# A change to a kernel

A Trainium2 kernel in Tile for eight cores. Each change is traced through the code before it is run; then its result is given, and at the end why.

## The inputs

From the reference program:

~~~python
D_MODEL = 2048
BATCH = 1
SEQ = 256
DEPTH = 1
D_MIX = D_MODEL
GM_GROUPS = 8
GM_DIM = 128
GM_WIDTH = GM_GROUPS * GM_DIM
CHUNK = 128
NA_HEADS = 16
HEAD_DIM = 64
NA_WIDTH = NA_HEADS * HEAD_DIM
IN_WIDTH = 2 * GM_WIDTH + 3 * NA_WIDTH
GRID_W = 64
NA_ROWS = 8
NA_COLS = 16
N_KEYS = 128
N_EXPERTS = N_KEYS * N_KEYS
PEER_HEADS = 8
PEER_QDIM = 256
PEER_QHALF = PEER_QDIM // 2
PEER_TOPK = 16
PEER_CHUNK = 128
ALPHA = (2.0 * DEPTH) ** 0.25
BETA = (8.0 * DEPTH) ** -0.25
LN_EPS = 1e-5
kernel_name = "hymba_gmlp_natten_peer_deepnorm"
_first_inputs = setup_float32
_narrow_inputs = setup_float32
~~~

The reference program's inputs, by name, type and shape, before any split over the cores:

~~~text
x: bfloat16 [1, 256, 2048]
w_in: bfloat16 [1, 2048, 5120]
b_in: bfloat16 [1, 5120]
v_norm_g: bfloat16 [1, 1024]
v_norm_b: bfloat16 [1, 1024]
w_spatial: bfloat16 [1, 8, 128, 128]
b_spatial: bfloat16 [1, 8, 128]
rpb: bfloat16 [1, 16, 15, 31]
w_out: bfloat16 [1, 2048, 2048]
b_out: bfloat16 [1, 2048]
ln1_g: bfloat16 [1, 2048]
ln1_b: bfloat16 [1, 2048]
peer_wq: bfloat16 [1, 2048, 2048]
peer_subkeys: bfloat16 [1, 8, 2, 128, 128]
peer_u: bfloat16 [1, 16384, 2048]
peer_v: bfloat16 [1, 16384, 2048]
ln2_g: bfloat16 [1, 2048]
ln2_b: bfloat16 [1, 2048]
~~~

## The kernel

This version passes the check below. Parts that the changes do not touch are left out, as marked.

~~~python
import ml_dtypes
import numpy as np
import concourse.bass as bass
from concourse import mybir
ALL = ("core_a", "core_b", "hbm")
ALPHA = 2.0 ** 0.25
EPS = 1e-5
BF = mybir.dt.bfloat16
F32 = mybir.dt.float32
I32 = mybir.dt.int32
OP = mybir.AluOpType
AF = mybir.ActivationFunctionType
GROUPS = [list(range(8))]
KB = 1024
def input_shard_spec():
    return {
        "w_spatial": (None, ALL, None, None),
        "b_spatial": (None, ALL, None),
        "v_norm_g": (None, ALL),
        "v_norm_b": (None, ALL),
        "rpb": (None, ALL, None, None),
        "w_out": (None, None, ALL),
# ... lines 23 to 27 left out
    }
def _window_mask():
    col = np.arange(64)
    start = np.clip(col - 8, 0, 48)
    kcol = np.arange(64)[None, :]
    inside = (kcol >= start[:, None]) & (kcol < start[:, None] + 16)
    m = np.where(inside, 0.0, -1e30).astype(np.float32)
    return np.concatenate([m[::-1], m[::-1]], axis=0)
def _codes():
    c = [b for b in range(16)] + [16 + b for b in range(8)]
    c += [a * 16 + b for a in (2, 3) for b in range(5)]
    c += [a * 16 + b for a in (4, 5, 6, 7) for b in range(3)]
    c += [a * 16 for a in range(8, 16)]
    return np.array(c, dtype=np.int32)
def kernel(tc, ins, outs):
    nc = tc.nc
    out = outs[0]
    V, A, G, T, S = nc.vector, nc.scalar, nc.gpsimd, nc.tensor, nc.sync
    codes = _codes()
    NC_ = len(codes)
# ... lines 48 to 61 left out
    with tc.sbuf_pool(name="sb", bufs=1) as sb, tc.psum_pool(name="ps", bufs=1) as ps:
        def at(kb, shape, dt=BF, name=None):
            return sb.tile(shape, dt, name=name, tag=name, offset=int(round(kb * KB)))
        def bank_a(shape, dt=F32, name="pa"):
            return ps.tile(shape, dt, name=name, tag="a", bufs=4)
        def bank_b(shape, dt=F32, name="pb"):
            return ps.tile(shape, dt, name=name, tag="b", bufs=4)
        def bc(ap, axis, shape):
            return ap.unsqueeze(axis).to_broadcast(shape)
        E0 = 64
# ... lines 72 to 77 left out
        ident2 = at(c0, [128, 2, 128], name="ident2")
        ident = ident2[:, 0, :]
        iota_bf = ident2[:, 1, :]
        pr = at(c0 + 0.5, [128, 3, 32], F32, name="pr")
        stg8 = at(c0 + 0.875, [128, 8, 12], F32, name="stg8")
        sm = at(c0 + 1.25, [128, 64], F32, name="sm")
# ... lines 84 to 92 left out
        skT = at(115, [128, 2, 128], F32, name="skT")
        xs = at(46, [128, 2, 256], name="xs")
        zr = at(c1 + 2.8125, [128, 8, 4, 16], name="zr")
        zT = at(56, [128, 2, 256], name="zT")
        zo = at(55, [128, 2, 256], name="zo")
        zsq = at(53, [128, 2, 256], F32, name="zsq")
        xTo = at(47, [128, 2, 256], name="xTo")
        sts = at(57, [128, 2, 2], F32, name="sts")
        stz = at(c0 + 1.5, [128, 8, 4], F32, name="stz")
        dg = at(148, [128, 2, 2, 128], F32, name="dg")
        ones32 = at(63, [128, 128], F32, name="ones32")
        brow = at(57.25, [1, 5, 128], name="brow")
        ones1 = at(58.5, [1, 256], name="ones1")
        onesf = at(59, [128, 128], name="onesf")
        rows = at(59.25, [32, 128], name="rows")
        rowv = at(62.25, [4, 128], name="rowv")
        lnV = at(62.75, [128, 4], F32, name="lnV")
        bsrow = at(59.5, [1, 128], name="bsrow")
        bor = at(59.75, [1, 256], name="bor")
        wsn = at(60.25, [128, 128], name="wsn")
        wsT = at(60.5, [128, 128], name="wsT")
        Cc = at(60.75, [128, 128], F32, name="Cc")
        bsb = at(61.25, [128, 128], F32, name="bsb")
        skn = at(61.75, [128, 2, 128], name="skn")
        qP = at(51, [128, 2, 256], name="qP")
# ... lines 118 to 121 left out
        xT = at(E0 + 28, [128, 16, 256], name="xT")
        wo = at(E0 + 36, [128, 16, 256], name="wo")
        mixg = [at(E0 + 44 + 4 * i, [128, 8, 256], name=f"mixg{i}") for i in range(2)]
        uT = at(m0, [128, 256], name="uT")
        kT = at(m0 + 1, [128, 256], name="kT")
        vg = at(m0 + 1.5, [128, 2, 128], F32, name="vg")
        vhat = at(m0 + 2.5, [128, 2, 128], name="vhat")
        vpad = at(m0 + 3, [128, 2, 2, 128], name="vpad")
        bias6 = at(m0 + 4, [128, 2, 6, 64], name="bias6")
        bm = at(m0 + 5.5, [128, 2, 6, 64], name="bm")
        PT = at(m0 + 9, [128, 2, 2, 256], name="PT")
        mixT = at(m0 + 11, [128, 2, 256], name="mixT")
        svs = at(52, [128, 256], F32, name="svs")
        pbuf4 = [at(48 + 0.5 * i, [128, 256], name=f"pbuf{i}") for i in range(4)]
        wq = at(140, [128, 16, 256], name="wq")
        gz = at(164, [128, 16, 258], name="gz")
        gzv = gz[:].rearrange("p (r j) c -> p j r c", j=2)
        W = at(172.5, [128, 16, 256], name="W")
        Gr = at(180.5, [128, 8, 16, 32], name="Gr")
        with tc.manual_schedule(engines={mybir.EngineType.PE, mybir.EngineType.SP, mybir.EngineType.DVE, mybir.EngineType.Activation, mybir.EngineType.Pool}):
            def after(inst, *froms):
                for f in froms:
                    tc.add_manual_dep(inst.ins, f.ins.name, mybir.DependencyInfo(mybir.DependencyClass.Sync, mybir.DependencyReason.DATA), reason="gate")
            S.dma_start(out=ident2[:].rearrange("p a b -> p (a b)"), in_=cb_d[:, 0:256])
            S.dma_start(out=xn[0][:], in_=ins["x"][0, 0:128, :])
            S.dma_start(out=xn[1][:], in_=ins["x"][0, 128:256, :])
            pid = S.partition_id()
            w_in = ins["w_in"][0].rearrange("(k p) (s c) -> p k s c", p=128, s=5)
            def w_load(s):
                S.dma_start(out=win[s][:], in_=w_in[:, :, s, bass.ds(pid * 128, 128)])
            w_load(2)
            b_in = ins["b_in"].rearrange("o (s c) -> o s c", s=5)
            S.dma_start(out=brow[:], in_=b_in[:, :, bass.ds(pid * 128, 128)])
            w_load(3)
            S.dma_start(out=cbt[:], in_=cb_d[:, 256:448])
            rp = ins["rpb"]
            for half, d0 in ((0, 5), (1, 4)):
                for h in range(2):
                    src = bass.AP(rp, h * 465 + d0 * 31 - 48, [[1, 64], [31, 6], [1, 64]])
                    S.dma_start(out=bias6[64 * half:64 * half + 64, h, :, :], in_=src)
            w_load(1)
            w_load(4)
            S.dma_start(out=rowv[0:1, :], in_=ins["v_norm_g"][0:1, :])
            S.dma_start(out=rowv[1:2, :], in_=ins["v_norm_b"][0:1, :])
            S.dma_start(out=rowv[2:4, :], in_=ins["ln1_g"][0, bass.ds(pid * 256, 256)].rearrange("(j c) -> j c", j=2))
            S.dma_start(out=bsrow[:], in_=ins["b_spatial"][0])
            S.dma_start(out=wsn[:], in_=ins["w_spatial"][0, 0])
            w_load(0)
            S.dma_start(out=xs[:], in_=ins["x"][0].rearrange("(a p) d -> p a d", p=128)[:, :, bass.ds(pid * 256, 256)])
            S.dma_start(out=bor[:], in_=ins["b_out"][0:1, :])
            S.dma_start(out=skn[:], in_=ins["peer_subkeys"][0, 0].rearrange("h n k -> n h k"))
            S.dma_start(out=rows[0:16, :], in_=ins["ln1_g"][0].rearrange("(k c) -> k c", k=16))
            S.dma_start(out=rows[16:32, :], in_=ins["ln1_b"][0].rearrange("(k c) -> k c", k=16))
            UT, UN, VT = [], [], {}
            ubase = (84, 88, 128, 132, 64, 68)
            def u_load(n, *gates):
                un = at(ubase[n % 6], [128, 2048], name=f"un{n}")
                UN.append(un)
                after(S.dma_start(out=un[:], in_=ins["peer_u"][0, n * 128:(n + 1) * 128, :]), *gates)
            def u_transpose(n, engines):
                ut = at(4 * n, [128, 16, 128], name=f"ut{n}")
                UT.append(ut)
                for half in range(2):
                    tp = bank_b([128, 8, 128], BF, name="tpu")
                    for kk in range(8):
                        k = 8 * half + kk
                        T.transpose(tp[:, kk, :], UN[n][:, k * 128:(k + 1) * 128], ident)
                    if engines[half] == "v":
                        V.tensor_copy(ut[:, 8 * half:8 * half + 8, :], tp[:])
                    else:
                        A.copy(ut[:, 8 * half:8 * half + 8, :], tp[:])
            def v_load(n, *gates):
                vt = at(E0 + 4 * n, [128, 2048], name=f"v{n}")
                VT[n] = vt
                after(S.dma_start(out=vt[:], in_=ins["peer_v"][0, n * 128:(n + 1) * 128, :]), *gates)
            G.memset(onesf[:], 1.0)
            G.memset(ones1[:], 1.0)
            G.memset(ones32[:], 1.0)
            V.tensor_copy(identf, ident)
            G.memset(expo[:], -0.5)
            G.memset(vpad[:], 0.0)
            G.memset(qP[:], 0.0)
            with tc.collective(
                replica_groups=GROUPS,
                shared_outs=[stg8[:], mixg[0][:], mixg[1][:], gzv[:, 0, :, 0:256], gzv[:, 1, :, 0:256], stz[:], zr[:], pr[:], Gr[:]],
                sems=9,
            ) as cc:
                warm = bank_a([128, 128], name="warm")
                for _ in range(20):
                    T.matmul(warm[:], onesf[:], onesf[:], start=True, stop=True)
                tps = [bank_b([128, 4, 256], BF, name="tp") for _ in range(4)]
                for a in range(2):
                    for k in range(16):
                        T.transpose(tps[k // 4][:, k % 4, a * 128:(a + 1) * 128], xn[a][:, k * 128:(k + 1) * 128], ident)
                for j in range(4):
                    if j % 2 == 0:
                        V.tensor_copy(xT[:, 4 * j:4 * j + 4, :], tps[j][:])
                    else:
                        A.copy(xT[:, 4 * j:4 * j + 4, :], tps[j][:])
                def proj_t(s, name):
                    p = bank_a([128, 256], name=name)
                    for k in range(16):
                        T.matmul(p[:], win[s][:, k, :], xT[:, k, :], start=(k == 0), stop=False)
                    T.matmul(p[:], brow[0:1, s, :], ones1[:], start=False, stop=True)
                    return p
                def proj_n(s, name):
                    p = bank_a([128, 2, 128], name=name)
                    for a in range(2):
                        for k in range(16):
                            T.matmul(p[:, a, :], xT[:, k, a * 128:(a + 1) * 128], win[s][:, k, :], start=(k == 0), stop=False)
                        T.matmul(p[:, a, :], ones1[0:1, 0:128], brow[0:1, s, :], start=False, stop=True)
                    return p
# ... lines 234 to 243 left out
                for i in range(4):
                    a, h = divmod(i, 2)
                    pS = bank_a([128, 256], name="pS")
                    pSs.append(pS)
                    sl = 2 if a == 0 else 0
                    T.matmul(pS[:], qP[:, h, a * 128:(a + 1) * 128], kT[:], start=True, stop=False)
                    T.matmul(pS[:], flip, bm[:, h, sl:sl + 4, :].rearrange("p i c -> p (i c)"), start=False, stop=True)
                for i in range(4):
                    V.tensor_reduce(am[:, i:i + 1], pSs[i][:], axis=mybir.AxisListType.X, op=OP.max, negate=True)
                    A.activation(pbuf4[i][:], pSs[i][:], AF.Exp, bias=am[:, i:i + 1], accum_out=am[:, 4 + i:5 + i])
                for i in range(4):
# ... lines 255 to 258 left out
                for a in range(2):
                    V.bn_stats(stv[:, a, :], vg[:, a, :])
                cc.remote_dma_broadcast_einops(stg8[:], stv[:].rearrange("p a s -> p (a s)"), remote_sem=cc.sems[0], repeat="R p f -> S p R f")
                cc.wait_inc(cc.sems[0], 16, acquire=[stg8[:]])
                for h in range(2):
                    tp = bank_b([128, 2, 256], BF, name="tpp")
                    for kt in range(2):
                        for a in range(2):
                            T.transpose(tp[:, kt, a * 128:(a + 1) * 128], pbuf4[2 * a + h][:, kt * 128:(kt + 1) * 128], ident)
                    gate = V.tensor_copy(PT[:, h], tp[:])
                tp = bank_b([128, 4], BF, name="tpr")
                T.transpose(tp[:], rowv[:], ident[0:4, 0:4])
                V.tensor_copy(lnV[:], tp[:])
                tp = bank_b([128, 128], BF, name="tpw")
                T.transpose(tp[:], wsn[:], ident)
                V.tensor_copy(wsT[:], tp[:])
                after(S.dma_start(out=wo[:], in_=ins["w_out"][0].rearrange("(k p) c -> p k c", p=128)), gate)
                pva = proj_n(4, "pva")
                for h in range(2):
                    A.copy(vpad[:, :, h, 64 * h:64 * h + 64], pva[:, :, 64 * h:64 * h + 64])
                pu = bank_a([128, 256], name="pu")
                psv = bank_b([128, 2, 128], name="psv")
                for k in range(16):
                    T.matmul(pu[:], win[0][:, k, :], xT[:, k, :], start=(k == 0), stop=False)
                    if k == 3:
                        pO = bank_a([128, 256], name="pO")
# ... lines 285 to 292 left out
                        V.tensor_copy(mixT[:, 1, :], pO[:])
                        cc.remote_dma_broadcast_einops(mixg[1][:], mixT[:, 1, :], remote_sem=cc.sems[1], repeat="R p f -> S p R f")
                        cc.wait_inc(cc.sems[1], 16, acquire=[mixg[1][:]])
                        prs = bank_b([128, 2, 128], name="prs")
                        T.matmul(prs[:, 0, :], onesf[:], wsT[:], start=True, stop=True)
                        T.matmul(prs[:, 1, :], ones1[0:1, 0:128], bsrow[:], start=True, stop=True)
                        for a in range(2):
                            V.tensor_scalar(vhat[:, a, :], vg[:, a, :], sm[:, 2 * a:2 * a + 1], sm[:, 6 + a:7 + a], op0=OP.subtract, op1=OP.mult)
                        V.tensor_copy(bsb[:], prs[:, 1, :])
                        V.scalar_tensor_tensor(Cc[:], prs[:, 0, :], lnV[:, 1:2], bsb[:], op0=OP.mult, op1=OP.add)
                    if k == 13:
                        for a in range(2):
                            T.matmul(psv[:, a, :], vhat[:, a, :], wsT[:], start=True, stop=True)
                T.matmul(pu[:], brow[0:1, 0, :], ones1[:], start=False, stop=True)
                A.activation(uT[:], pu[:], AF.Gelu)
                V.scalar_tensor_tensor(svs[:].rearrange("p (a c) -> p a c", a=2), psv[:], lnV[:, 0:1], bc(Cc[:], 1, [128, 2, 128]), op0=OP.mult, op1=OP.add)
                gate = V.tensor_tensor(mixT[:, 0, :], svs[:], uT[:], op=OP.mult)
                cc.remote_dma_broadcast_einops(mixg[0][:], mixT[:, 0, :], remote_sem=cc.sems[2], repeat="R p f -> S p R f")
                cc.wait_inc(cc.sems[2], 16, acquire=[mixg[0][:]])
                u_load(0, gate)
                u_load(1)
                tp = bank_b([128, 2, 256], BF, name="tpx")
                for j in range(2):
                    for a in range(2):
                        T.transpose(tp[:, j, a * 128:(a + 1) * 128], xs[:, a, j * 128:(j + 1) * 128], ident)
                A.copy(xTo[:], tp[:])
                tp = bank_b([128, 2, 16], BF, name="tpr")
                T.transpose(tp[:].rearrange("p s k -> p (s k)"), rows[:], ident[0:32, 0:32])
                A.copy(gz[:, :, 256:258].rearrange("p k s -> p s k"), tp[:])
                tp = bank_b([128, 2, 128], BF, name="tps")
                for f in range(2):
                    T.transpose(tp[:, f, :], skn[:, f, :], ident)
                A.copy(skT[:], tp[:])
                pzs = [bank_a([128, 256], name="pz") for _ in range(2)]
                for j in range(2):
                    T.matmul(pzs[j][:], bor[0:1, j * 128:(j + 1) * 128], ones1[:], start=True, stop=False)
                    for r in range(8):
                        T.matmul(pzs[j][:], wo[:, 8 + r, j * 128:(j + 1) * 128], mixg[1][:, r, :], start=False, stop=False)
                pst = bank_b([128, 2, 2], name="pst")
                for j in range(2):
                    for r in range(8):
                        T.matmul(pzs[j][:], wo[:, r, j * 128:(j + 1) * 128], mixg[0][:, r, :], start=False, stop=(r == 7))
                    V.scalar_tensor_tensor(zT[:, j, :], xTo[:, j, :], ALPHA, pzs[j][:], op0=OP.mult, op1=OP.add)
                    V.tensor_scalar(zo[:, j, :], zT[:, j, :], lnV[:, 2 + j:3 + j], None, op0=OP.mult)
                    A.activation(zsq[:, j, :], zT[:, j, :], AF.Square)
                    cc.remote_dma_broadcast_einops(gzv[:, j, :, 0:256], zo[:, j, :], remote_sem=cc.sems[3 + j], repeat="R p f -> S p R f")
                    cc.wait_inc(cc.sems[3 + j], 16, acquire=[gzv[:, j, :, 0:256]])
                u_transpose(0, "va")
                for a in range(2):
                    for j in range(2):
                        T.matmul(pst[:, a, 0:1], zT[:, j, a * 128:(a + 1) * 128], onesf[:, 0:1], start=(j == 0), stop=(j == 1))
                    for j in range(2):
                        T.matmul(pst[:, a, 1:2], zsq[:, j, a * 128:(a + 1) * 128], ones32[:, 0:1], start=(j == 0), stop=(j == 1))
                gate = V.tensor_scalar(sts[:], pst[:], 1.0 / 2048, None, op0=OP.mult)
                cc.remote_dma_broadcast_einops(stz[:], sts[:].rearrange("p a s -> p (a s)"), remote_sem=cc.sems[5], repeat="R p f -> S p R f")
                cc.wait_inc(cc.sems[5], 16, acquire=[stz[:]])
                after(S.dma_start(out=wq[:], in_=ins["peer_wq"][0].rearrange("(k p) c -> p k c", p=128)), gate)
                u_load(2)
                S.dma_start(out=cwt[:], in_=ci_d[:])
                for n in range(3, 8):
                    u_load(n)
                for n, m in zip(range(8, 16), (2, 3, 4, 7, 8, 9, 10, 11)):
                    u_load(n)
                    v_load(m)
                korder = [2 * r + j for j in range(2) for r in range(8)]
                S4 = sm[:, 8:12]
# ... lines 359 to 366 left out
                for a in range(2):
                    V.tensor_scalar(dg[:, 1, a, :], identf, sm[:, 16 + a:17 + a], None, op0=OP.mult)
                def spread():
                    for i, dst in enumerate((nmu, rsb)):
                        pb = bank_b([128, 256], name="pb")
                        T.matmul(pb[:], ones32[:], dg[:, i].rearrange("p a t -> p (a t)"), start=True, stop=True)
                        V.tensor_copy(dst[:], pb[:])
                gelu = []
                late = {9: 0, 10: 1, 11: 5, 12: 6, 13: 12, 14: 13, 15: 14}
                hc = [at(c1 + 3.875 + 0.03125 * i, [128, 2], F32, name=f"hc{i}") for i in range(3)]
                hs = [at(122 + i, [128, 256], F32, name=f"hs{i}") for i in range(2)]
                def hidden(n):
                    ph = bank_a([128, 258], name="ph")
                    for j, k in enumerate(korder):
                        T.matmul(ph[:], UT[n][:, k, :], gz[:, k, :], start=(j == 0), stop=(j == 15))
                    return ph
                def hidden_out(n, ph):
                    c, t = hc[n % 3], hs[n % 2]
                    V.tensor_copy(c[:], ph[:, 256:258])
                    V.scalar_tensor_tensor(t[:], nmu[:], c[:, 0:1], ph[:, 0:256], op0=OP.mult, op1=OP.add)
                    G.tensor_tensor(t[:], t[:], rsb[:], op=OP.mult)
                    gelu.append(A.activation(W[:, n, :], t[:], AF.Gelu, bias=c[:, 1:2]))
                    if n in late:
                        v_load(late[n], gelu[n])
                u_transpose(1, "aa")
                ph0 = hidden(0)
                ph1 = hidden(1)
                spread()
                hidden_out(0, ph0)
                hidden_out(1, ph1)
                cc.remote_dma_broadcast_einops(zr[:], zT[:].rearrange("p j (a t) -> p (j a) t", a=2), remote_sem=cc.sems[8], rearrange="R p q (S t) -> S p R q t")
                cc.wait_inc(cc.sems[8], 16, acquire=[zr[:]])
                t0 = 120
                qTs = at(t0, [128, 2, 256], F32, name="qTs")
                picks = at(112, [16, 3, 256], F32, name="picks")
                pqs = [bank_a([128, 258], name="pqs") for _ in range(2)]
                for f in range(2):
                    for j, k in enumerate(korder):
                        T.matmul(pqs[f][:], wq[:, k, f * 128:(f + 1) * 128], gz[:, k, :], start=(j == 0), stop=(j == 15))
                for f in range(2):
                    c = hc[2 - 2 * f]
                    V.tensor_copy(c[:], pqs[f][:, 256:258])
                    V.scalar_tensor_tensor(qTs[:, f, :], nmu[:], c[:, 0:1], pqs[f][:, 0:256], op0=OP.mult, op1=OP.add)
                    V.tensor_tensor(qTs[:, f, :], qTs[:, f, :], rsb[:], op=OP.mult)
                    V.tensor_scalar(qTs[:, f, :], qTs[:, f, :], c[:, 1:2], None, op0=OP.add)
                u_transpose(2, "va")
                u_transpose(3, "aa")
                pk3s = []
                def topk(a):
                    pss = bank_a([128, 2, 128], name="pss")
                    for f in range(2):
                        T.matmul(pss[:, f, :], qTs[:, f, a * 128:(a + 1) * 128], skT[:, f, :], start=True, stop=True)
                    b0 = 116 + 8 * a
                    ee = at(b0, [128, 2, 128], I32, name=f"ee{a}")
                    mr = at(b0 + 1, [128, 128], F32, name=f"mr{a}")
                    v16 = at(b0 + 1.5, [128, 2, 16], F32, name=f"v16{a}")
                    idx = at(b0 + 1.625, [128, 2, 16], I32, name=f"idx{a}")
                    idxf = at(b0 + 1.75, [128, 2, 16], BF, name=f"idxf{a}")
                    cand = at(b0 + 1.875, [128, 64], F32, name=f"cand{a}")
                    cnd2 = at(b0 + 2.125, [128, 64], F32, name=f"cnd2{a}")
                    c16 = at(b0 + 2.375, [128, 16], F32, name=f"c16{a}")
                    ab = at(b0 + 2.4375, [128, 2, 16], I32, name=f"ab{a}")
                    abf = at(b0 + 2.5625, [128, 2, 16], BF, name=f"abf{a}")
                    pk3 = at(b0 + 2.6875, [128, 3, 16], F32, name=f"pk3{a}")
                    ge = at(b0 + 2.875, [128, 24], F32, name=f"ge{a}")
                    eq = at(b0 + 3, [128, 2, 16, 16], BF, name=f"eq{a}")
                    V.scalar_tensor_tensor(ee[:], pss[:].bitcast(I32), -128, bc(iotai[:, 0:128], 1, [128, 2, 128]), op0=OP.bitwise_and, op1=OP.bitwise_or)
                    yield
# ... lines 435 to 481 left out
                    yield
                    pk3s.append(pk3)
                gens = [topk(a) for a in range(2)]
                for g in gens:
# ... lines 486 to 488 left out
                for n in range(2, 4):
                    phs.append(hidden(n))
                    u_transpose(2 + n, "aa")
                for i, _ in enumerate(zipped):
                    if i == 8:
                        hidden_out(2, phs[0])
                    if i == 20:
                        hidden_out(3, phs[1])
                for g in gens:
                    for _ in g:
                        pass
                ph4 = hidden(4)
                u_transpose(6, "aa")
                ph5 = hidden(5)
                for a in range(2):
                    pkp = bank_a([16, 3, 128], name="pkp")
                    for f in range(3):
                        T.transpose(pkp[:, f, :], pk3s[a][:, f, :], identf)
                    (V.tensor_copy, A.copy)[a](picks[:, :, a * 128:(a + 1) * 128], pkp[:])
                cc.remote_dma_broadcast_einops(pr[:], picks[:], remote_sem=cc.sems[6], rearrange="R k c (S t) -> S (R k) c t")
                cc.wait_inc(cc.sems[6], 16, acquire=[pr[:]])
                OH1 = at(148, [128, 32, 128], name="OH1")
                OH2 = at(156, [128, 32, 128], name="OH2")
                Gs = at(140, [128, 128, 32], name="Gs")
                def one_hots(b):
                    for t in range(4 * b, 4 * b + 4):
                        V.tensor_scalar(OH2[:, t, :], iota_bf, pr[:, 1, t:t + 1], None, op0=OP.is_equal)
                        V.tensor_scalar(OH1[:, t, :], iota_bf, pr[:, 0, t:t + 1], pr[:, 2, t:t + 1], op0=OP.is_equal, op1=OP.mult)
                def gates(b):
                    pg = bank_a([128, 4, 128], name="pg")
                    for i in range(4):
                        T.matmul(pg[:, i, :], OH2[:, 4 * b + i, :], OH1[:, 4 * b + i, :], start=True, stop=True)
                    A.copy(Gs[:, :, 4 * b:4 * b + 4].rearrange("p n t -> p t n"), pg[:])
                batches = {5: (0,), 6: (1, 2), 7: (3,), 8: (4, 5), 9: (6,), 10: (7,)}
                hidden_out(4, ph4)
                for n in range(5, 12):
                    hidden_out(n, ph5 if n == 5 else hidden(n))
                    u_transpose(2 + n, "aa")
                    for b in batches.get(n - 1, ()):
                        gates(b)
                    for b in batches.get(n, ()):
                        one_hots(b)
                cc.remote_dma_broadcast_einops(Gr[:], Gs[:], remote_sem=cc.sems[7], rearrange="R p (S n) t -> S p R n t")
                cc.wait_inc(cc.sems[7], 16, acquire=[Gr[:]])
                def weigh(*ns):
                    for n in ns:
                        w3 = W[:, n, :].rearrange("p (r t) -> p r t", r=8)
                        V.tensor_tensor(w3, w3, Gr[:, :, n, :], op=OP.mult)
                vorder = (2, 3, 4, 7, 8, 9, 10, 11, 0, 1, 5, 6, 12, 13, 14, 15)
                for n in range(12, 16):
                    hidden_out(n, hidden(n))
                    if n == 13:
                        weigh(*vorder[:4])
                    if n == 14:
                        weigh(*vorder[4:8])
                    if n < 14:
                        u_transpose(2 + n, "aa")
                weigh(*vorder[8:])
                v_load(15)
            ys = {(0, 0): at(0, [128, 8, 256], name="ys0"),
                  (1, 0): at(4, [128, 8, 192], name="ys10"),
                  (1, 1): at(7, [128, 8, 64], name="ys11")}
            parts = {0: ((0, 4),), 1: ((0, 3), (3, 4))}
            yr = {(0, 0): at(8, [128, 8, 256], name="yr0"),
                  (1, 0): at(12, [128, 8, 192], name="yr10"),
                  (1, 1): at(15, [128, 8, 64], name="yr11")}
# ... lines 555 to 567 left out
            zr2 = at(36, [128, 4, 128], name="zr2")
            zn = at(35, [128, 2, 256], name="zn")
            for i, nm in enumerate(("ln1_g", "ln1_b", "ln2_g", "ln2_b")):
                S.dma_start(out=lnr[:, i, :], in_=bass.AP(ins[nm], 0, [[0, 16], [256, 8], [1, 256]]))
            with tc.collective(
                replica_groups=GROUPS, shared_outs=[t_[:] for t_ in list(yr.values()) + og + og1], sems=6
            ) as cc:
                def expand(a, part, bank, mid={}):
                    s0, s1 = parts[a][part]
                    py = [bank([128, 512], name="py") for _ in range(s0, s1)]
# ... lines 578 to 592 left out
                    cc.remote_dma_broadcast_einops(dst[:], mine[:].rearrange("p c f -> p (c f)"), remote_sem=sem, rearrange="R (S a) (c f) -> S (a c) R f", sizes=dict(c=8))
                    cc.wait_inc(sem, 16, acquire=[dst[:]])
                def reduce(a, part):
                    s0, s1 = parts[a][part]
                    sl = slice(64 * s0, 64 * s1)
                    src = yr[a, part][:]
                    psum = bank_a([128, 64 * (s1 - s0)], name="psum")
                    for r in range(8):
                        T.matmul(psum[:], ident, src[:, r, :], start=(r == 0), stop=(r == 7))
                    tot = psum[:]
                    V.scalar_tensor_tensor(z2[a][:, sl], res[:, a, sl], ALPHA, tot, op0=OP.mult, op1=OP.add, accum_out=st[a][:, part, 0:1])
                    V.scalar_tensor_tensor(sq[:, sl], z2[a][:, sl], 1.0, z2[a][:, sl], op0=OP.mult, op1=OP.mult, accum_out=st[a][:, part, 1:2])
                    if part == 0:
                        V.tensor_scalar(st[a][:, 0, 1:2], st[a][:, 0, 1:2], 256.0 * EPS, None, op0=OP.add)
                def finish(a):
                    pm = bank_a([128, 2], name="pm")
                    np_ = len(parts[a])
# ... lines 610 to 618 left out
                    if a == 0:
                        cc.remote_dma_broadcast_einops(og[0][:], on[0][:], remote_sem=cc.sems[3], repeat="R (a c) f -> S (R a) (c f)", sizes=dict(c=8))
                        cc.wait_inc(cc.sems[3], 16, acquire=[og[0][:]])
                        S.dma_start(out=out[0, 0:128, :], in_=og[0][:])
                    else:
                        rows = out[0, 128:256, :].rearrange("(r h a) f -> h r a f", r=8, h=2)
                        for h in range(2):
                            cc.remote_dma_broadcast_einops(og1[h][:], on[1][64 * h:64 * h + 64, :], remote_sem=cc.sems[4 + h], repeat="R (a c) f -> S (R a) (c f)", sizes=dict(c=8))
                        for h in range(2):
                            cc.wait_inc(cc.sems[4 + h], 16, acquire=[og1[h][:]])
                            (S, A)[h].dma_start(out=rows[h], in_=og1[h][:])
                st6 = at(33.5, [128, 2, 6], F32, name="st6")
                def residual_in():
                    tp = bank_b([128, 2, 2, 128], BF, name="tpn")
                    for a in range(2):
                        for j in range(2):
                            T.transpose(tp[:, a, j, :], zr2[:, 2 * j + a, :], ident)
                    A.copy(zn[:], tp[:].rearrange("p a j c -> p a (j c)"))
                    for a in range(2):
                        s_ = sm[:, 32 + 8 * a:40 + 8 * a]
                        V.bn_stats(st6[:, a, :], zn[:, a, :])
                        V.bn_aggr(s_[:, 0:2], st6[:, a, :])
                        V.scalar_tensor_tensor(s_[:, 1:2], s_[:, 0:1], s_[:, 0:1], s_[:, 1:2], op0=OP.mult, op1=OP.add)
                def residual_out():
                    pm = bank_b([128, 2, 2], name="pm1")
                    for a in range(2):
                        s_ = sm[:, 32 + 8 * a:40 + 8 * a]
                        T.matmul(pm[:, a, :], blk, s_[:, 0:2], start=True, stop=True)
                    for a in range(2):
                        s_ = sm[:, 32 + 8 * a:40 + 8 * a]
# ... lines 649 to 652 left out
                    for a in range(2):
                        s_ = sm[:, 32 + 8 * a:40 + 8 * a]
                        V.tensor_scalar(res[:, a, :], zn[:, a, :], s_[:, 0:1], s_[:, 4:5], op0=OP.subtract, op1=OP.mult)
                        V.tensor_tensor(res[:, a, :], res[:, a, :], lnr[:, 0, :], op=OP.mult)
                        V.tensor_tensor(res[:, a, :], res[:, a, :], lnr[:, 1, :], op=OP.add)
                for q in range(4):
                    V.tensor_copy(zr2[:, q, :].rearrange("p (t r) -> p t r", r=8), zr[:, :, q, :].rearrange("p r t -> p t r"))
                expand(0, 0, bank_a, {3: residual_in, 7: residual_out})
                expand(1, 0, bank_b, {5: lambda: reduce(0, 0), 8: lambda: finish(0)})
                expand(1, 1, bank_b)
                reduce(1, 0)
                reduce(1, 1)
                finish(1)
~~~

## The check

Each version is built for the chip and then run in the instruction-level simulator with its race detector on. The run must end, and the outputs must be finite and agree with the reference within bounds. A version can fail by a data race, a semaphore race, a deadlock, NaN or inf, wrong values, a read of memory that it has not written, or a refusal by the build. The simulator fills memory that was never written with NaN and refuses most reads of bytes that still belong to an earlier tile. Tile gives a tile its slot at its first write; tiles of one tag take their slots in the order in which the code first writes them, while other ready work may be reordered; a deadlock over slots is found when the kernel is built.

## Change 1, to the kernel above

~~~diff
--- before.py
+++ after.py
@@ -104,8 +104,9 @@
         brow = at(57.25, [1, 5, 128], name="brow")
         ones1 = at(58.5, [1, 256], name="ones1")
         onesf = at(59, [128, 128], name="onesf")
-        rows = at(59.25, [32, 128], name="rows")
-        rowv = at(62.25, [4, 128], name="rowv")
+        rows = at(59.25, [128, 2, 16], name="rows")
+        rowg = at(40, [1, 256], name="rowg")
+        rowv = at(62.25, [2, 128], name="rowv")
         lnV = at(62.75, [128, 4], F32, name="lnV")
         bsrow = at(59.5, [1, 128], name="bsrow")
         bor = at(59.75, [1, 256], name="bor")
@@ -135,7 +136,7 @@
         pbuf4 = [at(48 + 0.5 * i, [128, 256], name=f"pbuf{i}") for i in range(4)]
         wq = at(140, [128, 16, 256], name="wq")
         gz = at(164, [128, 16, 258], name="gz")
-        gzv = gz[:].rearrange("p (r j) c -> p j r c", j=2)
+        gzv = gz[:].rearrange("p (k j) c -> p j k c", j=2)
         W = at(172.5, [128, 16, 256], name="W")
         Gr = at(180.5, [128, 8, 16, 32], name="Gr")
         with tc.manual_schedule(engines={mybir.EngineType.PE, mybir.EngineType.SP, mybir.EngineType.DVE, mybir.EngineType.Activation, mybir.EngineType.Pool}):
@@ -163,29 +164,42 @@
             w_load(4)
             S.dma_start(out=rowv[0:1, :], in_=ins["v_norm_g"][0:1, :])
             S.dma_start(out=rowv[1:2, :], in_=ins["v_norm_b"][0:1, :])
-            S.dma_start(out=rowv[2:4, :], in_=ins["ln1_g"][0, bass.ds(pid * 256, 256)].rearrange("(j c) -> j c", j=2))
+            S.dma_start(out=rowg[:], in_=ins["ln1_g"][0:1, bass.ds(pid * 256, 256)])
             S.dma_start(out=bsrow[:], in_=ins["b_spatial"][0])
             S.dma_start(out=wsn[:], in_=ins["w_spatial"][0, 0])
             w_load(0)
             S.dma_start(out=xs[:], in_=ins["x"][0].rearrange("(a p) d -> p a d", p=128)[:, :, bass.ds(pid * 256, 256)])
             S.dma_start(out=bor[:], in_=ins["b_out"][0:1, :])
             S.dma_start(out=skn[:], in_=ins["peer_subkeys"][0, 0].rearrange("h n k -> n h k"))
-            S.dma_start(out=rows[0:16, :], in_=ins["ln1_g"][0].rearrange("(k c) -> k c", k=16))
-            S.dma_start(out=rows[16:32, :], in_=ins["ln1_b"][0].rearrange("(k c) -> k c", k=16))
-            UT, UN, VT = [], [], {}
+            S.dma_start(out=rows[:, 0, :], in_=ins["ln1_g"][0].rearrange("(p k) -> p k", k=16))
+            S.dma_start(out=rows[:, 1, :], in_=ins["ln1_b"][0].rearrange("(p k) -> p k", k=16))
+            UT, UN, VT = {}, [], {}
             ubase = (84, 88, 128, 132, 64, 68)
+            blockwise = (2, 7, 8, 12, 13, 14, 15)
             def u_load(n, *gates):
-                un = at(ubase[n % 6], [128, 2048], name=f"un{n}")
+                src = ins["peer_u"][0, n * 128:(n + 1) * 128, :]
+                if n in blockwise:
+                    un = at(ubase[n % 6], [128, 4, 512], name=f"un{n}")
+                    for i in range(4):
+                        after(S.dma_start(out=un[32 * i:32 * i + 32, :, :], in_=src[:, 512 * i:512 * i + 512].rearrange("(g b) c -> b g c", b=32)), *gates)
+                else:
+                    un = at(ubase[n % 6], [128, 2048], name=f"un{n}")
+                    after(S.dma_start(out=un[:], in_=src), *gates)
                 UN.append(un)
-                after(S.dma_start(out=un[:], in_=ins["peer_u"][0, n * 128:(n + 1) * 128, :]), *gates)
+            def u_blocks(n):
+                ut = at(4 * n, [128, 16, 128], name=f"ut{n}")
+                UT[n] = ut
+                for g in range(4):
+                    V.transpose(ut[:, :, 32 * g:32 * g + 32], UN[n][:, g, :].rearrange("p (a k) -> p k a", k=16))
             def u_transpose(n, engines):
+                if n in blockwise:
+                    return u_blocks(n)
                 ut = at(4 * n, [128, 16, 128], name=f"ut{n}")
-                UT.append(ut)
+                UT[n] = ut
                 for half in range(2):
                     tp = bank_b([128, 8, 128], BF, name="tpu")
                     for kk in range(8):
-                        k = 8 * half + kk
-                        T.transpose(tp[:, kk, :], UN[n][:, k * 128:(k + 1) * 128], ident)
+                        T.transpose(tp[:, kk, :], UN[n][:, 8 * half + kk::16], ident)
                     if engines[half] == "v":
                         V.tensor_copy(ut[:, 8 * half:8 * half + 8, :], tp[:])
                     else:
@@ -266,9 +280,12 @@
                         for a in range(2):
                             T.transpose(tp[:, kt, a * 128:(a + 1) * 128], pbuf4[2 * a + h][:, kt * 128:(kt + 1) * 128], ident)
                     gate = V.tensor_copy(PT[:, h], tp[:])
-                tp = bank_b([128, 4], BF, name="tpr")
-                T.transpose(tp[:], rowv[:], ident[0:4, 0:4])
-                V.tensor_copy(lnV[:], tp[:])
+                tp = bank_b([128, 6], BF, name="tpr")
+                T.transpose(tp[:, 0:2], rowv[:], ident[0:2, 0:2])
+                for j in range(2):
+                    T.transpose(tp[:, 2 + 2 * j:3 + 2 * j], rowg[0:1, j::2], ident[0:1, 0:1])
+                V.tensor_copy(lnV[:, 0:2], tp[:, 0:2])
+                V.tensor_copy(lnV[:, 2:4], tp[:, 2::2])
                 tp = bank_b([128, 128], BF, name="tpw")
                 T.transpose(tp[:], wsn[:], ident)
                 V.tensor_copy(wsT[:], tp[:])
@@ -314,28 +331,26 @@
                 tp = bank_b([128, 2, 256], BF, name="tpx")
                 for j in range(2):
                     for a in range(2):
-                        T.transpose(tp[:, j, a * 128:(a + 1) * 128], xs[:, a, j * 128:(j + 1) * 128], ident)
+                        T.transpose(tp[:, j, a * 128:(a + 1) * 128], xs[:, a, j::2], ident)
                 A.copy(xTo[:], tp[:])
-                tp = bank_b([128, 2, 16], BF, name="tpr")
-                T.transpose(tp[:].rearrange("p s k -> p (s k)"), rows[:], ident[0:32, 0:32])
-                A.copy(gz[:, :, 256:258].rearrange("p k s -> p s k"), tp[:])
+                A.copy(gz[:, :, 256:258].rearrange("p k s -> p s k"), rows[:])
                 tp = bank_b([128, 2, 128], BF, name="tps")
                 for f in range(2):
                     T.transpose(tp[:, f, :], skn[:, f, :], ident)
                 A.copy(skT[:], tp[:])
                 pzs = [bank_a([128, 256], name="pz") for _ in range(2)]
                 for j in range(2):
-                    T.matmul(pzs[j][:], bor[0:1, j * 128:(j + 1) * 128], ones1[:], start=True, stop=False)
+                    T.matmul(pzs[j][:], bor[0:1, j::2], ones1[:], start=True, stop=False)
                     for r in range(8):
-                        T.matmul(pzs[j][:], wo[:, 8 + r, j * 128:(j + 1) * 128], mixg[1][:, r, :], start=False, stop=False)
+                        T.matmul(pzs[j][:], wo[:, 8 + r, j::2], mixg[1][:, r, :], start=False, stop=False)
                 pst = bank_b([128, 2, 2], name="pst")
                 for j in range(2):
                     for r in range(8):
-                        T.matmul(pzs[j][:], wo[:, r, j * 128:(j + 1) * 128], mixg[0][:, r, :], start=False, stop=(r == 7))
+                        T.matmul(pzs[j][:], wo[:, r, j::2], mixg[0][:, r, :], start=False, stop=(r == 7))
                     V.scalar_tensor_tensor(zT[:, j, :], xTo[:, j, :], ALPHA, pzs[j][:], op0=OP.mult, op1=OP.add)
                     V.tensor_scalar(zo[:, j, :], zT[:, j, :], lnV[:, 2 + j:3 + j], None, op0=OP.mult)
                     A.activation(zsq[:, j, :], zT[:, j, :], AF.Square)
-                    cc.remote_dma_broadcast_einops(gzv[:, j, :, 0:256], zo[:, j, :], remote_sem=cc.sems[3 + j], repeat="R p f -> S p R f")
+                    cc.remote_dma_broadcast_einops(gzv[:, j, :, 0:256], zo[:, j, :], remote_sem=cc.sems[3 + j], repeat="R (p k) t -> S (R p) k t", sizes=dict(k=8))
                     cc.wait_inc(cc.sems[3 + j], 16, acquire=[gzv[:, j, :, 0:256]])
                 u_transpose(0, "va")
                 for a in range(2):
@@ -346,7 +361,7 @@
                 gate = V.tensor_scalar(sts[:], pst[:], 1.0 / 2048, None, op0=OP.mult)
                 cc.remote_dma_broadcast_einops(stz[:], sts[:].rearrange("p a s -> p (a s)"), remote_sem=cc.sems[5], repeat="R p f -> S p R f")
                 cc.wait_inc(cc.sems[5], 16, acquire=[stz[:]])
-                after(S.dma_start(out=wq[:], in_=ins["peer_wq"][0].rearrange("(k p) c -> p k c", p=128)), gate)
+                after(S.dma_start(out=wq[:], in_=ins["peer_wq"][0].rearrange("(p k) c -> p k c", p=128)), gate)
                 u_load(2)
                 S.dma_start(out=cwt[:], in_=ci_d[:])
                 for n in range(3, 8):
@@ -394,6 +409,7 @@
                 spread()
                 hidden_out(0, ph0)
                 hidden_out(1, ph1)
+                u_transpose(2, "vv")
                 cc.remote_dma_broadcast_einops(zr[:], zT[:].rearrange("p j (a t) -> p (j a) t", a=2), remote_sem=cc.sems[8], rearrange="R p q (S t) -> S p R q t")
                 cc.wait_inc(cc.sems[8], 16, acquire=[zr[:]])
                 t0 = 120
@@ -409,7 +425,6 @@
                     V.scalar_tensor_tensor(qTs[:, f, :], nmu[:], c[:, 0:1], pqs[f][:, 0:256], op0=OP.mult, op1=OP.add)
                     V.tensor_tensor(qTs[:, f, :], qTs[:, f, :], rsb[:], op=OP.mult)
                     V.tensor_scalar(qTs[:, f, :], qTs[:, f, :], c[:, 1:2], None, op0=OP.add)
-                u_transpose(2, "va")
                 u_transpose(3, "aa")
                 pk3s = []
                 def topk(a):
@@ -505,6 +520,10 @@
                     for f in range(3):
                         T.transpose(pkp[:, f, :], pk3s[a][:, f, :], identf)
                     (V.tensor_copy, A.copy)[a](picks[:, :, a * 128:(a + 1) * 128], pkp[:])
+                hidden_out(4, ph4)
+                u_transpose(7, "vv")
+                hidden_out(5, ph5)
+                u_transpose(8, "vv")
                 cc.remote_dma_broadcast_einops(pr[:], picks[:], remote_sem=cc.sems[6], rearrange="R k c (S t) -> S (R k) c t")
                 cc.wait_inc(cc.sems[6], 16, acquire=[pr[:]])
                 OH1 = at(148, [128, 32, 128], name="OH1")
@@ -512,22 +531,23 @@
                 Gs = at(140, [128, 128, 32], name="Gs")
                 def one_hots(b):
                     for t in range(4 * b, 4 * b + 4):
-                        V.tensor_scalar(OH2[:, t, :], iota_bf, pr[:, 1, t:t + 1], None, op0=OP.is_equal)
+                        G.tensor_scalar(OH2[:, t, :], iota_bf, pr[:, 1, t:t + 1], None, op0=OP.is_equal)
                         V.tensor_scalar(OH1[:, t, :], iota_bf, pr[:, 0, t:t + 1], pr[:, 2, t:t + 1], op0=OP.is_equal, op1=OP.mult)
                 def gates(b):
                     pg = bank_a([128, 4, 128], name="pg")
                     for i in range(4):
                         T.matmul(pg[:, i, :], OH2[:, 4 * b + i, :], OH1[:, 4 * b + i, :], start=True, stop=True)
                     A.copy(Gs[:, :, 4 * b:4 * b + 4].rearrange("p n t -> p t n"), pg[:])
-                batches = {5: (0,), 6: (1, 2), 7: (3,), 8: (4, 5), 9: (6,), 10: (7,)}
-                hidden_out(4, ph4)
-                for n in range(5, 12):
-                    hidden_out(n, ph5 if n == 5 else hidden(n))
-                    u_transpose(2 + n, "aa")
+                batches = {6: (0,), 7: (1, 2), 8: (3, 4), 9: (5, 6), 10: (7,)}
+                ahead = {6: 9, 7: 10, 8: 11, 10: 12, 11: 13}
+                for n in range(6, 12):
+                    hidden_out(n, hidden(n))
                     for b in batches.get(n - 1, ()):
                         gates(b)
                     for b in batches.get(n, ()):
                         one_hots(b)
+                    if n in ahead:
+                        u_transpose(ahead[n], "aa")
                 cc.remote_dma_broadcast_einops(Gr[:], Gs[:], remote_sem=cc.sems[7], rearrange="R p (S n) t -> S p R n t")
                 cc.wait_inc(cc.sems[7], 16, acquire=[Gr[:]])
                 def weigh(*ns):
@@ -537,12 +557,12 @@
                 vorder = (2, 3, 4, 7, 8, 9, 10, 11, 0, 1, 5, 6, 12, 13, 14, 15)
                 for n in range(12, 16):
                     hidden_out(n, hidden(n))
+                    if n < 14:
+                        u_transpose(2 + n, "vv")
                     if n == 13:
                         weigh(*vorder[:4])
                     if n == 14:
                         weigh(*vorder[4:8])
-                    if n < 14:
-                        u_transpose(2 + n, "aa")
                 weigh(*vorder[8:])
                 v_load(15)
             ys = {(0, 0): at(0, [128, 8, 256], name="ys0"),
@@ -633,7 +653,7 @@
                     for a in range(2):
                         for j in range(2):
                             T.transpose(tp[:, a, j, :], zr2[:, 2 * j + a, :], ident)
-                    A.copy(zn[:], tp[:].rearrange("p a j c -> p a (j c)"))
+                    A.copy(zn[:].rearrange("p a (c j) -> p a j c", j=2), tp[:])
                     for a in range(2):
                         s_ = sm[:, 32 + 8 * a:40 + 8 * a]
                         V.bn_stats(st6[:, a, :], zn[:, a, :])
~~~

### Trace

1. Hunks in order.
 - `rows` becomes [128,2,16] at 59.25. `rowg` [1,256] is new at 40. `rowv` shrinks to [2,128].
 - `gzv` has an axis renamed.
 - Loads: `rowg` replaces `rowv[2:4]`; `rows` is loaded as `(p k)`; `UT` becomes a dict; tiles in `blockwise` load as four DMAs; `u_blocks` uses `V.transpose`; the PE path slices `8 * half + kk::16`.
 - `tpr` becomes [128,6] with column transposes of `rowg`; `lnV` is filled by two copies.
 - `xs`, `bor`, `wo` are sliced `j::2`; the `rows` transpose goes; the `gz` broadcast gets a new pattern.
 - `wq` is loaded as `(p k) c`.
 - `u_transpose(2)` moves ahead of the `zr` broadcast.
 - `hidden_out(4)`, `hidden_out(5)` and transposes 7 and 8 move ahead of the `pr` broadcast.
 - OH2 moves to Pool; `batches` changes and `ahead` is new.
 - Transposes 14 and 15 come before `weigh`.
 - `zn` is interleaved.

2. Layout of z. Old feature: d = 128k+p. New candidate: d = 16p+k. Core R owns d = 256R+c. With `j::2`, partition i of `zT[:, j, :]` holds c = 2i+j. `xs[:, a, j::2]`, `bor[0:1, j::2]` and `wo[:, r, j::2]` each have 128 columns and agree on that. Then d = 16(16R + i//8) + 2(i%8) + j. The broadcast `R (p k) t -> S (R p) k t` with k=8 sends i to partition 16R+i//8, slot i%8, and `gzv` maps slot k of half j to gz column block 2k+j. For R=3, i=21, j=1: c=43, d=811; partition 50, block 11; 16·50+11=811. The last case, R=7, i=127, j=1, gives d=2047, partition 127, block 15. The mapping holds.

3. Does the changed broadcast cover gz? Eight senders times 16 partitions is 128; times 8 slots times 256 tokens fills each half. The view strides are those of the old `(r j)`, so the acquired ranges are the same. The source is a plain [128,256] tile. The `og[0]` broadcast uses the same partition split `(a c)` to `(R a)`, with `sizes=dict(c=8)` and a wait of 16. The new destination differs in that its k rows are 516 elements apart instead of contiguous. The Trainium skill's DMA page says an SBUF-side later dimension may not step partitions; on the destination k is an element step inside the row, while the source partitions run 0..127 in order and form a single uniform step. No printed line shows a conflict.

4. Other users of d = 16p+k. `rows[:, s, :]` loads ln1[16p+k], and `A.copy` puts it at gz[p,k,256+s]: 16 values times 2, all written by two DMAs first. `wq` `(p k) c` with p=128 gives row 16p+k. The PE transposes read `UN[n][:, k::16]`, 128 columns 16p+k, onto partition p. `korder` sums every block once. Consistent.

5. Blockwise tiles. The DMAs put u[32g+b, 512i+c] at un[32i+b, g, c], with i=0..3 covering all 128 partitions. The view `(a k) -> k a` has c = 16a+k. A 32×32 block transpose gives ut[32i+a, k, 32g+b] = u[32g+b, 512i+16a+k]; with p=32i+a this is u[e,16p+k]. For i=2, a=5, k=3, g=1, b=7: feature 1107 = 16·69+3, e=39. Correct. The Trainium skill's Vector page says the DVE transposes 32×32 blocks independently, SBUF to SBUF, which is what is needed here. Sizes: each block's inner run is 32, with 16 blocks in the free dims. All is bf16 in SBUF.

6. Could columns of `tpr` be damaged? The PSUM page of the Trainium skill says a 2-byte transpose writes aligned pairs and pads an odd last slot with zero. Columns 0–1 are one pair. `2 + 2 * j` gives columns 2 and 4, so the zeros land in 3 and 5. `tp[:, 2::2]` reads 2 and 4 only. lnV[:,2+j] is then ln1_g[256R+2i+j], matching zo. The operands are [1,128] with `ident[0:1, 0:1]`, the same form as the rowv transpose with one row.

7. Does `rowg` at 40..40.5 KiB collide? The named printed neighbours are `ut10` (40..44) and `xs` at 46. `ut10` is written at n=7, long after the `lnV` copies. The values of m0 and the win and xn places are left out, so an earlier overlap cannot be formed; Tile orders overlapping tiles in any case. `rows` now takes 64 bytes at 59.25, less than before.

8. Statistics and residual. The `pst` sums run over all i and j, so order does not matter. `zr2[:, 2*j+a, :]` transposes to tp[token, a, j, i]; `zn` viewed as `(c j) -> j c` writes it to column 2i+j, natural order. `lnr` is natural, so res stays natural. Good.

9. Order of transposes against `hidden`. Done before the loop: 0–8. In the loop, `ahead`: 9 at n=6, 10 at 7, 11 at 8, 12 at 10, 13 at 11, then 14 at 12 and 15 at 13. `hidden(9)` follows 9, `hidden(12)` follows 12, `hidden(15)` follows 15. Every `UT[n]` key exists before use, and `UN` is appended in order 0..15.

10. Can the SP queue block for ever? u_load(8) waits for un2's readers (transpose 2, now earlier); u_load(13) for un7; u_load(14) for un8; u_load(15) for un9. The late loads: v0 at 64, written in hidden_out(9), needs un10 read, done at n=7. v1 at 68 after gelu 10 needs un11, done at 8. v5 at 84 after gelu 11 needs un12, done at 10. v6 at 88 after gelu 12 needs un13, done at 11. Each reader precedes its overwriter in program order, so no cycle.

11. PSUM slots. ph4, ph5, pkp0 and pkp1 fill tag a's four slots. Their readers, the pkp copies and then hidden_out(4) and (5), precede `hidden(6)`. In the loop a hidden tile is drained before `gates` takes one. Tag b loses users. Closed.

12. `one_hots` and `gates`: 0 at n=6 then gates at 7; 1,2 at 7 then 8; 3,4 at 8 then 9; 5,6 at 9 then 10; 7 at 10 then 11. All eight end before the Gr broadcast. The Pool `tensor_scalar` has SBUF operands only: iota_bf, OH2 and an fp32 `pr` scalar. The GPSIMD page of the Trainium skill warns of reads from partitions another Q7 core wrote; `pr` arrives by DMA and each core reads its own partitions. `pr` is acquired before the loop, and PE's read of OH2 is a tracked cross-engine dependency.

13. Moving `hidden_out(4)` and `(5)` before the `pr` broadcast puts only local work ahead of it. Inputs ph4 and ph5, UT and gz are complete without `pr`, so no core waits on a peer's picks first. `hc` and `hs` reuse stays in program order. Transposes 14 and 15 before `weigh` write 56..64, whose phase-one tiles (zT, ones32, lnV) had their last uses before the loop.

14. Weighing. No printed line gives a fault. The riskiest new accesses are the 3-D `V.transpose`, closed by the index algebra in step 5, and the gz broadcast with strided destination, closed by step 3. What remains is acceptance of these forms by the builder, which the printed lines do not decide. The forecast is a pass, with a refusal by the build as the main alternative.

Verdict before the run: it passes the check (chance of passing: 76 in 100).

### Result

The version passed the check.

## Why change 1 passed

A near version deadlocked:

~~~text
concourse.bass_interp.DeadlockException: Deadlock detected!
Tile rowg_125 (needed by I-186, InstDMACopy from kernel.py::167) is waiting for a slot of tag 'rowg' (without tag= or offset=, a tile's tag is its name) of pool 'sb' (bufs=1); live tiles on the bytes of that tag's free slots: brow_121.
If tiles on the same bytes must be live at the same time, give one of them other bytes, for example with offset= or a larger ring window.
Core 0, ins I-187, InstDMACopy from kernel.py::168 deadlocked waiting for instruction I-186, InstDMACopy from kernel.py::167 to start in instruction I-187
[cut]
~~~

From that version to this one:

~~~diff
--- before.py
+++ after.py
@@ -106,5 +106,5 @@
         onesf = at(59, [128, 128], name="onesf")
         rows = at(59.25, [128, 2, 16], name="rows")
-        rowg = at(58, [1, 256], name="rowg")
+        rowg = at(40, [1, 256], name="rowg")
         rowv = at(62.25, [2, 128], name="rowv")
         lnV = at(62.75, [128, 4], F32, name="lnV")
@@ -281,9 +281,10 @@
                             T.transpose(tp[:, kt, a * 128:(a + 1) * 128], pbuf4[2 * a + h][:, kt * 128:(kt + 1) * 128], ident)
                     gate = V.tensor_copy(PT[:, h], tp[:])
-                tp = bank_b([128, 4], BF, name="tpr")
+                tp = bank_b([128, 6], BF, name="tpr")
                 T.transpose(tp[:, 0:2], rowv[:], ident[0:2, 0:2])
                 for j in range(2):
-                    T.transpose(tp[:, 2 + j:3 + j], rowg[0:1, j::2], ident[0:1, 0:1])
-                V.tensor_copy(lnV[:], tp[:])
+                    T.transpose(tp[:, 2 + 2 * j:3 + 2 * j], rowg[0:1, j::2], ident[0:1, 0:1])
+                V.tensor_copy(lnV[:, 0:2], tp[:, 0:2])
+                V.tensor_copy(lnV[:, 2:4], tp[:, 2::2])
                 tp = bank_b([128, 128], BF, name="tpw")
                 T.transpose(tp[:], wsn[:], ident)
~~~

The change could most easily have broken at the address of `rowg`. `brow` at 57.25 holds 5 × 128 bf16, 1280 bytes, so it ends at 58.5. At 58, the 512 bytes of `rowg` fell inside it.

The near version's message says `rowg_125` waits for a slot while `brow_121` is live, and that I-187, the next DMA, waits for I-186 to start. `brow` is released only after its last reader, `T.matmul(pu[:], brow[0:1, 0, :], ones1[:], start=False, stop=True)`. It follows, on PE, the matmuls that read `win[0]`, whose `w_load(0)` stands behind `rowg` on SP. The `rowg` transposes also precede that matmul on PE. The cycle's inner links are read from the code; the message names the two tiles and the two DMAs.

The line `rowg = at(40, [1, 256], name="rowg")` gives it other bytes. Among the tiles whose addresses are printed only `ut10` (40 to 44) shares them, and it is written at n=7, long after `lnV`. The rule comes from the message: a tile waits while bytes it needs are live.

The second hunk guards another risk. By the PSUM skill page, a lone transpose into column 3 would zero column 2; columns 2 and 4 avoid that. The near version never reached it (not run).

On a chip. No chip run of this version is shown, and a pass in the simulator leaves that open.

The trace in hindsight. No single step pins the pass; steps 2 to 6 close the layout, and step 6's pair argument is the strongest.

Step 7 is false where it says "Tile orders overlapping tiles in any case": the near version's overlap deadlocked, because ordering meant waiting for a release that lay behind the waiting DMA. Step 7 also rested on left-out addresses; the result settles 40.

Step 10 is false in "Each reader precedes its overwriter in program order": `u_load(8)` is written before `u_transpose(2, "vv")`, and likewise 13, 14 and 15 before transposes 7, 8 and 9. SP waits there, but neither those transposes nor the work queued ahead of them needs a load queued behind the waiting one, so there is no cycle.

The result settles step 14's doubt over acceptance by the builder.

To carry over. When a new tile gets a fixed offset, compute the byte ends of its neighbours. For any that is live, check whether its last reader needs a load queued behind the new tile's first write.
